# A change to a kernel

A Trainium2 kernel in Tile. Each change is traced through the code before it is run; then its result is given, and at the end why.

## The inputs

From the reference program:

~~~python
D_MODEL = 2048
BATCH = 1
SEQ = 256
DEPTH = 1
ATT_HEAD_DIM = 64
ATT_Q_HEADS = 16
ATT_KV_HEADS = 4
ATT_GROUP = ATT_Q_HEADS // ATT_KV_HEADS
WINDOW = 128
ATT_BLOCK = WINDOW
ATT_WIDTH = ATT_Q_HEADS * ATT_HEAD_DIM
KV_WIDTH = ATT_KV_HEADS * ATT_HEAD_DIM
POOL_WINDOWS = (2, 4, 8, 16)
POOL_GROUPS = len(POOL_WINDOWS)
POOL_WIDTH = D_MODEL // 2
POOL_GROUP_DIM = POOL_WIDTH // POOL_GROUPS
D_INNER = D_MODEL
SSM_HEAD_DIM = 64
SSM_HEADS = D_INNER // SSM_HEAD_DIM
SSM_GROUPS = 4
HEADS_PER_GROUP = SSM_HEADS // SSM_GROUPS
D_STATE = 128
CONV_K = 4
CHUNK = 128
CONV_CH = D_INNER + 2 * SSM_GROUPS * D_STATE
N_BRANCH = 3
D_FF = -(-8 * D_MODEL // (3 * 256)) * 256
EPS = 1e-6
IN_WIDTHS = (ATT_WIDTH, KV_WIDTH, KV_WIDTH, POOL_WIDTH, D_INNER, CONV_CH, SSM_HEADS, N_BRANCH * D_MODEL)
IN_COLS = sum(IN_WIDTHS)
kernel_name = 'hybrid_gated_swa_pool_ssd_block'
_drawn_inputs = setup_inputs
def setup_inputs(seed: int = 0) -> dict:
    key = jax.random.key(seed)
    ks = jax.random.split(key, 24)
    f32 = jnp.float32
    def nrm(k, shape, scale):
        return jax.random.normal(k, shape, f32) * scale
    dt0 = jnp.exp(jax.random.uniform(ks[6], (DEPTH, SSM_HEADS), f32, np.log(1e-3), np.log(1e-1)))
    dt_bias = dt0 + jnp.log(-jnp.expm1(-dt0))
    a_log = jnp.log(jax.random.uniform(ks[7], (DEPTH, SSM_HEADS), f32, 1.0, 16.0))
    return {
        'x': nrm(ks[0], (BATCH, SEQ, D_MODEL), 1.0),
        'ln1_w': 1.0 + nrm(ks[1], (DEPTH, D_MODEL), 0.05),
        'w_in': nrm(ks[2], (DEPTH, D_MODEL, IN_COLS), D_MODEL ** -0.5),
        'attn_sink': nrm(ks[3], (DEPTH, ATT_Q_HEADS), 0.5),
        'conv_w': nrm(ks[4], (DEPTH, CONV_K, CONV_CH), CONV_K ** -0.5),
        'conv_b': nrm(ks[5], (DEPTH, CONV_CH), 0.02),
        'dt_bias': dt_bias,
        'a_log': a_log,
        'd_skip': 1.0 + nrm(ks[8], (DEPTH, SSM_HEADS), 0.1),
        'ssm_norm_w': 1.0 + nrm(ks[9], (DEPTH, D_INNER), 0.05),
        'pool_w': nrm(ks[10], (DEPTH, POOL_GROUPS, POOL_GROUP_DIM, POOL_GROUP_DIM), POOL_GROUP_DIM ** -0.5),
        'pool_scale': 1.0 + nrm(ks[11], (DEPTH, POOL_WIDTH), 0.1),
        'w_attn_br': nrm(ks[12], (DEPTH, ATT_WIDTH, D_MODEL), ATT_WIDTH ** -0.5),
        'w_pool_br': nrm(ks[13], (DEPTH, POOL_WIDTH, D_MODEL), POOL_WIDTH ** -0.5),
        'w_ssm_br': nrm(ks[14], (DEPTH, D_INNER, D_MODEL), D_INNER ** -0.5),
        'w_out': nrm(ks[15], (DEPTH, D_MODEL, D_MODEL), D_MODEL ** -0.5),
        'ln2_w': 1.0 + nrm(ks[16], (DEPTH, D_MODEL), 0.05),
        'w_gate_up': nrm(ks[17], (DEPTH, D_MODEL, 2 * D_FF), D_MODEL ** -0.5),
        'w_down': nrm(ks[18], (DEPTH, D_FF, D_MODEL), D_FF ** -0.5),
        'final_w': 1.0 + nrm(ks[19], (D_MODEL,), 0.05),
    }
def setup_inputs(seed=0):
    import zlib
    import numpy as np
    out = dict(_drawn_inputs(seed))
    spreads = {}
    factors = {'attn_sink': 8.0, 'conv_b': 4.188}
    for name, (base, spread) in spreads.items():
        noise = np.random.default_rng([zlib.crc32(name.encode()), seed]).standard_normal(out[name].shape)
        drawn = base * np.exp(spread * noise) if base else spread * noise
        out[name] = __import__('jax').numpy.asarray(drawn.astype(out[name].dtype))
    for name, factor in factors.items():
        out[name] = (out[name] * factor).astype(out[name].dtype)
    return out
~~~

## The kernel

This version passes the check below.

~~~python
from collections import deque
from contextlib import ExitStack
import numpy as np
import concourse.bass as bass
import concourse.tile as tile
from concourse import mybir
from concourse._compat import with_exitstack
F32 = mybir.dt.float32
F32R = mybir.dt.float32r
AF = mybir.ActivationFunctionType
ALU = mybir.AluOpType
AX = mybir.AxisListType
P = 128
D = 2048
SEQ = 256
T = SEQ // P
EPS = 1e-6
KD = D // P
HD = 64
KVH = 4
QG = 4
C_Q = 0
C_K = 1024
C_V = 1280
C_U = 1536
C_Z = 2560
C_XBC = 4608
C_DT = 7680
C_G = 7712
NB = 512
POOL_WINDOWS = (2, 4, 8, 16)
PADW = 16
SSM_HEADS = 32
GROUPS = 4
HPG = 8
DFF = 5632
FB = DFF // NB
FF_PARTS = (range(0, 4), range(4, 8), range(8, FB))
NEG = -1e30
K_LE = 0
K_GT = 128
K_MC = 256
K_MP = 384
K_IV = 512
K_N = K_IV + 4 * PADW
def constants():
    c = np.zeros((P, K_N), np.float32)
    r = np.arange(P)
    c[:, K_LE:K_LE + P] = r[:, None] <= r[None, :]
    c[:, K_GT:K_GT + P] = r[:, None] > r[None, :]
    c[:, K_MC:K_MC + P] = np.where(r[None, :] > r[:, None], 0.0, NEG)
    c[:, K_MP:K_MP + P] = np.where(r[None, :] <= r[:, None], 0.0, NEG)
    for g, w in enumerate(POOL_WINDOWS):
        n = np.minimum(np.arange(PADW) + 1, w).astype(np.float32)
        c[:, K_IV + g * PADW:K_IV + (g + 1) * PADW] = np.float32(1.0) / n
    return np.concatenate([np.eye(P, dtype=np.float32), c], axis=1)
@with_exitstack
def hybrid_block(ctx: ExitStack, tc: tile.TileContext, ins, out):
    nc = tc.nc
    pe, dve, act, pool, sp = nc.tensor, nc.vector, nc.scalar, nc.gpsimd, nc.sync
    const = ctx.enter_context(tc.tile_pool(name="const", bufs=1))
    wpool = ctx.enter_context(tc.tile_pool(name="wpool", bufs=1))
    work = ctx.enter_context(tc.tile_pool(name="work", bufs=1))
    small = ctx.enter_context(tc.tile_pool(name="small", bufs=1))
    ps_acc = ctx.enter_context(tc.tile_pool(name="ps_acc", bufs=4, space=bass.MemoryType.PSUM))
    ps_tr = ctx.enter_context(tc.tile_pool(name="ps_tr", bufs=2, space=bass.MemoryType.PSUM))
    ps_sm = ctx.enter_context(tc.tile_pool(name="ps_sm", bufs=2, space=bass.MemoryType.PSUM))
    def k4(shape, dt=F32, name="k4"):
        return work.tile([P, *shape], dt, tag="k4", name=name, bufs=25)
    def k2(shape, dt=F32, name="k2", tag="k2", bufs=6):
        return work.tile([P, *shape], dt, tag=tag, name=name, bufs=bufs)
    def k1(shape, dt=F32, name="k1", tag="k1", bufs=6):
        return work.tile([P, *shape], dt, tag=tag, name=name, bufs=bufs)
    def tiny(shape, name, bufs=2):
        return small.tile([P, *shape], F32, tag=name, name=name, bufs=bufs)
    def acc():
        return ps_acc.tile([P, NB], F32, tag="acc", name="acc")
    def tr():
        return ps_tr.tile([P, NB], F32, tag="tr", name="tr")
    def sm():
        return ps_sm.tile([P, NB], F32, tag="sm", name="sm")
    def bc(ap, shape):
        while ap.ndim < len(shape):
            ap = ap.unsqueeze(ap.ndim)
        return ap.broadcast_to(shape)
    tasks = deque()
    def side(n=1):
        for _ in range(min(n, len(tasks))):
            tasks.popleft()()
    def split(src, hi, lo, scale=None):
        if scale is None:
            act.copy(hi, src)
            dve.tensor_tensor(lo, src, hi.bitcast(F32), ALU.subtract)
        else:
            act.activation(hi, src, AF.Copy, scale=scale)
            dve.scalar_tensor_tensor(lo, src, scale, hi.bitcast(F32), ALU.mult, ALU.subtract)
    def weights(loads, shape):
        raw = wpool.tile([P, *shape], F32, tag="raw", name="raw", bufs=3)
        for to, src in loads:
            sp.dma_start(to(raw), src)
        n, cols = shape
        parts = []
        for h in range(2):
            a, b = h * (n // 2), (h + 1) * (n // 2)
            hi = wpool.tile([P, b - a, cols], F32R, tag="whi", name="whi", bufs=4)
            lo = wpool.tile([P, b - a, cols], F32R, tag="wlo", name="wlo", bufs=4)
            split(raw[:, a:b], hi, lo)
            parts.append((a, b, hi, lo))
        return parts
    def rows(w, k0, n, c0, cols):
        return w[k0 * P:(k0 + n) * P, c0:c0 + cols].rearrange("(k p) c -> p k c", p=P)
    class Parts:
        def __init__(self, n, name):
            self.t = [
                (k4([4, SEQ], F32R, f"{name}_hi"), k4([4, SEQ], F32R, f"{name}_lo")) for _ in range(n // 4)
            ]
        def hi(self, k):
            return self.t[k // 4][0][:, k % 4, :]
        def lo(self, k):
            return self.t[k // 4][1][:, k % 4, :]
        def two(self, k):
            hi, lo = self.t[k // 4]
            return hi[:, k % 4:k % 4 + 2, :], lo[:, k % 4:k % 4 + 2, :]
    def three(o, xh, xl, yh, yl, first, last):
        pe.matmul(o, lhsT=xh, rhs=yh, start=first, stop=False)
        pe.matmul(o, lhsT=xh, rhs=yl, start=False, stop=False)
        pe.matmul(o, lhsT=xl, rhs=yh, start=False, stop=last)
    def tokens_block(a, nk, loads_of, cols, before=None):
        accs = [acc() for _ in range(T)]
        step = 8 if cols <= 256 else 4
        for i in range(0, nk, step):
            n = min(step, nk - i)
            if before is not None:
                before(i)
            for s, e, hi, lo in weights(loads_of(i, n), [n, cols]):
                for t in range(T):
                    tok = slice(t * P, (t + 1) * P)
                    for j in range(e - s):
                        k = i + s + j
                        three(
                            accs[t][:, :cols], a.hi(k)[:, tok], a.lo(k)[:, tok], hi[:, j, :], lo[:, j, :],
                            k == 0, k == nk - 1,
                        )
                side()
        return accs
    def plain_loads(w, k0, c0, cols):
        return lambda i, n: [(lambda r: r[:, :, :], rows(w, k0 + i, n, c0, cols))]
    def channels_block(a, loads_of):
        accs = [acc() for _ in range(2)]
        for i in range(0, KD, 8):
            for s, e, hi, lo in weights(loads_of(i), [8, 256]):
                for j in range(e - s):
                    k = i + s + j
                    for c in range(2):
                        wh, wl = hi[:, j, c * P:(c + 1) * P], lo[:, j, c * P:(c + 1) * P]
                        three(accs[c][:, :SEQ], wh, wl, a.hi(k), a.lo(k), k == 0, k == KD - 1)
                side()
        return accs
    def plain_loads_c(w, c0):
        return lambda i: [(lambda r: r[:, :, :], rows(w, i, 8, c0, 256))]
    w_in = ins["w_in"][0]
    x_in = ins["x"][0].rearrange("(t p) c -> p t c", p=P)
    ones = const.tile([P, P], F32, name="ones")
    pool.memset(ones, 1.0)
    warm = sm()
    for _ in range(9):
        pe.matmul(warm[:, :P], lhsT=ones, rhs=ones, start=True, stop=True)
    ident = const.tile([P, P], F32, name="ident")
    cst = const.tile([P, K_N], F32, name="cst")
    xs4 = [k4([T, NB], F32, "x") for _ in range(4)]
    vec = k2([2, P], F32, name="vec")
    r0 = 0
    VEC = {}
    for name, n in (("ln2_w", 16), ("ssm_norm_w", 16), ("pool_scale", 8), ("conv_b", 24)):
        VEC[name] = r0, n
        r0 += n
    n_vec = r0
    def vec_load(name):
        a, n = VEC[name]
        pool.dma_start(vec[a:a + n, 0, :], ins[name][0].rearrange("(a c) -> a c", c=P))
    act.dma_start(ident, ins["cst"][:, :P])
    ln1 = k2([P], F32, "ln1")
    sp.dma_start(ln1[:KD, :], ins["ln1_w"][0].rearrange("(a c) -> a c", c=P))
    sp.dma_start(xs4[0], x_in[:, :, 0:NB])
    act.activation(tiny([1], "junk1"), ones[:, :1], AF.Square)
    vecs = const.tile([P, n_vec + 96], F32, name="vecs")
    vt = sm()
    ln1c = const.tile([P, KD], F32, name="ln1c")
    pe.transpose(vt[:, :KD], ln1[:KD, :], ident[:KD, :KD])
    dve.tensor_copy(ln1c, vt[:, :KD])
    def vcol(name, i):
        return vecs[:, VEC[name][0] + i:VEC[name][0] + i + 1]
    def convw(tap, i):
        c = n_vec + tap * 24 + i
        return vecs[:, c:c + 1]
    def rsqrt(ss, n, shape, name, more=EPS):
        v = tiny(shape, f"{name}_v", 1)
        r = tiny(shape, f"{name}_r", 1)
        q = tiny(shape, f"{name}_q", 1)
        dve.tensor_scalar(v, ss, 1.0 / n, more, ALU.mult, ALU.add)
        act.activation(r, v, AF.Sqrt)
        dve.reciprocal(r, r)
        dve.tensor_tensor(q, r, r, ALU.mult)
        dve.tensor_tensor(q, q, v, ALU.mult)
        dve.tensor_scalar(q, q, -0.5, 1.5, ALU.mult, ALU.add)
        dve.tensor_tensor(r, r, q, ALU.mult)
        return r
    def transposed(block, k0, dst, scale=None):
        for kk in range(0, 4, 2):
            p = tr().rearrange("p (k s) -> p k s", k=2)
            for k in range(2):
                for t in range(T):
                    pe.transpose(
                        p[:, k, t * P:(t + 1) * P], block[:, t, (kk + k) * P:(kk + k + 1) * P], ident
                    )
            if scale is None:
                hi, lo = dst.two(k0 + kk)
                split(p, hi, lo)
            else:
                for k in range(2):
                    kt = k0 + kk + k
                    split(p[:, k, :], dst.hi(kt), dst.lo(kt), scale(kt))
    def turn(block, k0, dst, scale=None):
        tt = k4([4, SEQ], F32, "tt")
        src = block.rearrange("p t (k j c) -> p t k j c", k=4, j=4)
        to = tt.rearrange("p k (t i s) -> p t k i s", t=T, i=4)
        def squares(rows_):
            for i in rows_:
                for j in range(4):
                    dve.transpose(to[32 * j:32 * j + 32, :, :, i, :], src[32 * i:32 * i + 32, :, :, j, :])
        def parts():
            if scale is None:
                hi, lo = dst.t[k0 // 4]
                split(tt, hi, lo)
            else:
                for k in range(4):
                    split(tt[:, k, :], dst.hi(k0 + k), dst.lo(k0 + k), scale(k0 + k))
        return [lambda: squares((0, 1)), lambda: squares((2, 3)), parts]
    h = Parts(KD, "h")
    ss1 = tiny([T, 4], "ss1", 1)
    def h_chunk(j):
        if j < 3:
            sp.dma_start(xs4[j + 1], x_in[:, :, (j + 1) * NB:(j + 2) * NB])
        transposed(xs4[j], 4 * j, h, lambda k: ln1c[:, k:k + 1])
        for t in range(T):
            junk = k2([NB], F32, "junk")
            if t:
                act.activation(junk, xs4[j][:, t, :], AF.Square, accum_out=ss1[:, t, j:j + 1])
            else:
                dve.scalar_tensor_tensor(
                    junk, xs4[j][:, t, :], 1.0, xs4[j][:, t, :], ALU.mult, ALU.mult, accum_out=ss1[:, t, j:j + 1]
                )
    le = cst[:, K_LE:K_LE + P]
    heads = const.tile([P, 3, SSM_HEADS], F32, name="heads")
    sink = const.tile([P, 16], F32, name="sink")
    nsink = const.tile([P, 16], F32, name="nsink")
    gt_r = const.tile([P, P], F32R, name="gt_r")
    rst = const.tile([P, SEQ], F32, name="rst")
    for name in ("ln2_w", "ssm_norm_w", "pool_scale", "conv_b"):
        vec_load(name)
    pool.dma_start(vec[:96, 1, :], ins["conv_w"][0].rearrange("k (a c) -> (k a) c", c=P))
    for i, name in enumerate(("dt_bias", "a_log", "d_skip")):
        pool.dma_start(heads[:, i, :], ins[name][0].partition_broadcast(P))
    pool.dma_start(sink, ins["attn_sink"][0].partition_broadcast(P))
    pool.dma_start(cst, ins["cst"][:, P:])
    def vdt_loads(i, n):
        return [
            (lambda r: r[:, :, 0:256], rows(w_in, i, n, C_V, 256)),
            (lambda r: r[:, :, 256:288], rows(w_in, i, n, C_DT, 32)),
        ]
    vdt = tokens_block(h, KD, vdt_loads, 288, lambda i: h_chunk(i // 4))
    ssum1 = tiny([T], "ssum1", 1)
    dve.tensor_reduce(ssum1, ss1, AX.X, ALU.add)
    rstd1 = rsqrt(ssum1, D, [T], "rs1")
    diag = k2([T, P], F32, "diag")
    for t in range(T):
        dve.tensor_scalar(diag[:, t, :], ident, rstd1[:, t:t + 1], None, ALU.mult)
    rp = sm()
    pe.matmul(rp[:, :SEQ], lhsT=ones, rhs=diag.rearrange("p a b -> p (a b)"), start=True, stop=True)
    dve.tensor_copy(rst, rp[:, :SEQ])
    v = work.tile([P, T, 256], F32, tag="v", name="v", bufs=1)
    dt_in = tiny([T, SSM_HEADS], "dt_in", 1)
    for t, a in enumerate(vdt):
        act.mul(v[:, t, :], a[:, 0:256], rstd1[:, t:t + 1])
        dve.scalar_tensor_tensor(
            dt_in[:, t, :], a[:, 256:288], rstd1[:, t:t + 1], heads[:, 0, :], ALU.mult, ALU.add
        )
    hs = [T, SSM_HEADS]
    dt = tiny(hs, "dt", 1)
    dta = tiny(hs, "dta", 1)
    dta_hi = small.tile([P, *hs], F32R, tag="dta_hi", name="dta_hi", bufs=1)
    dta_lo = tiny(hs, "dta_lo", 1)
    dec = tiny([2, SSM_HEADS], "dec", 1)
    def times():
        e_ = tiny(hs, "sp_e", 1)
        s_ = tiny(hs, "sp_s", 1)
        s2 = tiny(hs, "sp_s2", 1)
        pl = tiny(hs, "sp_p", 1)
        dve.scalar_tensor_tensor(e_, dt_in, -1.0, dt_in, ALU.mult, ALU.min)
        first = act.activation(e_, e_, AF.Exp)
        with tc.issue_after(first.ins):
            ea = const.tile([P, SSM_HEADS], F32, name="ea")
            act.activation(ea, heads[:, 1, :], AF.Exp)
        dve.tensor_scalar(s_, e_, 2.0, None, ALU.add)
        dve.reciprocal(s_, s_)
        dve.tensor_tensor(s_, s_, e_, ALU.mult)
        dve.tensor_tensor(s2, s_, s_, ALU.mult)
        top = 19
        dve.tensor_scalar(pl, s2, 2.0 / top, 2.0 / (top - 2), ALU.mult, ALU.add)
        for m in range(top - 4, 0, -2):
            dve.tensor_tensor(pl, pl, s2, ALU.mult)
            dve.tensor_scalar(pl, pl, 2.0 / m, None, ALU.add)
        dve.tensor_tensor(pl, pl, s_, ALU.mult)
        done = dve.scalar_tensor_tensor(dt, dt_in, 0.0, pl, ALU.max, ALU.add)
        dve.scalar_tensor_tensor(dta, dt, -1.0, ea.unsqueeze(1).broadcast_to([P, *hs]), ALU.mult, ALU.mult)
        dve.tensor_copy(dta_hi, dta)
        dve.tensor_tensor(dta_lo, dta, dta_hi.bitcast(F32), ALU.subtract)
        with tc.issue_after(done.ins):
            dve.tensor_scalar(nsink, sink, -1.0, None, ALU.mult)
            dve.tensor_copy(gt_r, cst[:, K_GT:K_GT + P])
    def times_sums():
        cs = sm()
        pe.matmul(cs[:, :SSM_HEADS], lhsT=le, rhs=dta[:, 1, :], start=True, stop=True)
        pe.matmul(
            cs[:, SSM_HEADS:2 * SSM_HEADS], lhsT=cst[:, K_GT:K_GT + P], rhs=dta[:, 0, :], start=True, stop=True
        )
        act.activation(dec.rearrange("p a b -> p (a b)"), cs[:, :2 * SSM_HEADS], AF.Exp)
    def vec_turn():
        vt2 = sm()
        pe.transpose(vt2[:, :n_vec], vec[:n_vec, 0, :], ident[:n_vec, :n_vec])
        pe.transpose(vt2[:, P:P + 96], vec[:96, 1, :], ident[:96, :96])
        dve.tensor_copy(vecs[:, :n_vec], vt2[:, :n_vec])
        dve.tensor_copy(vecs[:, n_vec:], vt2[:, P:P + 96])
    tasks.extend((times, vec_turn, *[lambda: None] * 5, times_sums))
    kT = [k1([SEQ], F32, "kT", "tk", 16) for _ in range(KVH)]
    qT = [k1([SEQ], F32, "qT", "tk", 16) for _ in range(8)]
    for c, a in enumerate(channels_block(h, plain_loads_c(w_in, C_K))):
        for n in range(2):
            half = slice(n * HD, (n + 1) * HD)
            for to in range(2):
                dve.tensor_tensor(
                    kT[2 * c + n][to * HD:(to + 1) * HD, :], a[half, :SEQ], rst[half, :], ALU.mult
                )
    for b in range(4):
        for c, a in enumerate(channels_block(h, plain_loads_c(w_in, C_Q + 256 * b))):
            dve.scalar_tensor_tensor(qT[2 * b + c], a[:, :SEQ], HD ** -0.5, rst, ALU.mult, ALU.mult)
    att = Parts(8, "att")
    att_s, att_p = {}, {}
    def att_scores(j):
        for n in range(T):
            nk = n + 1
            keys = slice(0, SEQ) if n else slice(0, P)
            w = nk * P
            S = k4([QG, w], F32, "S")
            att_s[j, n] = S
            mask = cst[:, K_MC:K_MC + SEQ] if n else cst[:, K_MP:K_MP + P]
            Sv = S.rearrange("p (i two) k -> p two i k", two=2)
            for par in range(2):
                half = slice(par * HD, (par + 1) * HD)
                p = tr()
                for i in range(2):
                    pe.matmul(
                        p[:, i * w:(i + 1) * w],
                        lhsT=qT[2 * j + i][half, n * P:(n + 1) * P],
                        rhs=kT[j][half, keys],
                        start=True,
                        stop=True,
                    )
                dve.tensor_tensor(
                    Sv[:, par],
                    p[:, :2 * w].rearrange("p (h k) -> p h k", h=2),
                    mask.unsqueeze(1).broadcast_to([P, 2, w]),
                    ALU.add,
                )
            nm = tiny([QG], "nm")
            den = tiny([QG], "den")
            es = tiny([QG], "es")
            dve.tensor_reduce(nm, S, AX.X, ALU.max, negate=True)
            dve.tensor_tensor(nm, nm, nsink[:, 4 * j:4 * j + 4], ALU.min)
            dve.tensor_tensor(es, sink[:, 4 * j:4 * j + 4], nm, ALU.add)
            for i in range(QG):
                act.activation(
                    S[:, i, :], S[:, i, :], AF.Exp, bias=nm[:, i:i + 1], accum_out=den[:, i:i + 1]
                )
            act.activation(es, es, AF.Exp)
            dve.tensor_tensor(den, den, es, ALU.add)
            dve.reciprocal(den, den)
            dve.tensor_tensor(S, S, bc(den, [P, QG, w]), ALU.mult)
    def att_turn(j, n):
        for s in range(n + 1):
            p = tr()
            for i in range(QG):
                pe.transpose(p[:, i * P:(i + 1) * P], att_s[j, n][:, i, s * P:(s + 1) * P], ident)
            pt = k2([QG, P], F32, "pt")
            (act.copy if s else dve.tensor_copy)(pt.rearrange("p a b -> p (a b)"), p)
            att_p[j, n, s] = pt.rearrange("p (i two) q -> p two i q", two=2)
    def att_values(j):
        o = sm()
        ov = o.rearrange("p (i s) -> p i s", i=2)
        for n in range(T):
            for par in range(2):
                for s in range(n + 1):
                    pe.matmul(
                        ov[par * HD:(par + 1) * HD, :, n * P:(n + 1) * P],
                        lhsT=v[:, s, j * HD:(j + 1) * HD],
                        rhs=att_p[j, n, s][:, par],
                        start=s == 0,
                        stop=s == n,
                    )
        hi, lo = att.two(2 * j)
        split(ov, hi, lo)
    tasks.append(lambda: att_scores(0))
    for j in range(KVH):
        if j + 1 < KVH:
            tasks.append(lambda j=j: att_scores(j + 1))
        tasks.append(lambda j=j: (att_turn(j, 0), att_turn(j, 1)))
        tasks.append(lambda j=j: att_values(j))
    def conv(a, ci, dst):
        x = k1([SEQ], F32, "cx", "cv", 4)
        c = k1([SEQ], F32, "cv", "cv", 4)
        dve.tensor_tensor(x, a[:, :SEQ], rst, ALU.mult)
        act.activation(c, x, AF.Identity, scale=convw(3, ci), bias=vcol("conv_b", ci))
        for tap in (2, 1, 0):
            d = 3 - tap
            dve.scalar_tensor_tensor(
                c[:, d:], x[:, :SEQ - d], convw(tap, ci), c[:, d:], ALU.mult, ALU.add
            )
        act.activation(dst, c, AF.Silu)
    BT, CT = [], []
    for b in range(4):
        for c, a in enumerate(channels_block(h, plain_loads_c(w_in, C_XBC + D + 256 * b))):
            d = k1([SEQ], F32, "bcT", "tk", 16)
            conv(a, 16 + 2 * b + c, d)
            (BT if b < 2 else CT).append(d)
    mix = {}
    def mix_decays(c, g):
        dd = []
        for part in (dta_hi, dta_lo):
            d = k4([HPG, P], F32R, "dd")
            dve.tensor_tensor(
                d,
                le.unsqueeze(1).broadcast_to([P, HPG, P]),
                bc((part.bitcast(F32) if part.dtype == F32R else part)[:, c, g * HPG:(g + 1) * HPG], [P, HPG, P]),
                ALU.mult,
            )
            dd.append(d)
        mix[c, g] = dd
    def mix_product(c, g):
        tok = slice(c * P, (c + 1) * P)
        p = sm()
        pe.matmul(p[:, :P], lhsT=BT[g][:, tok], rhs=CT[g][:, tok], start=True, stop=True)
        cb = k1([P], F32, "cb", "cb", 2)
        dve.tensor_tensor(cb, p[:, :P], le, ALU.mult)
        mt = k4([HPG, P], F32, "mt")
        for hh in range(0, HPG, 4):
            p = sm()
            for i, d in enumerate(mix[c, g]):
                pe.matmul(p, lhsT=gt_r, rhs=d[:, hh:hh + 4, :], start=i == 0, stop=i == 1)
            m_ = mt[:, hh:hh + 4, :]
            act.activation(m_, p.rearrange("p (a b) -> p a b", a=4), AF.Exp)
            dve.tensor_tensor(m_, m_, cb.unsqueeze(1).broadcast_to([P, 4, P]), ALU.mult)
        mix[c, g] = mt
    bnat = k2([GROUPS, P], F32, "bnat", "bnat", 1)
    def b_turn():
        p = tr()
        for g in range(GROUPS):
            pe.transpose(p[:, g * P:(g + 1) * P], BT[g][:, :P], ident)
        act.copy(bnat.rearrange("p a b -> p (a b)"), p)
    ys = []
    hv = [P, HPG, HD]
    xdts, sts = {}, {}
    def heads_of(ap):
        return ap.rearrange("p (h d) -> p h d", h=HPG)
    def ssd_turn(c, g, xT):
        y = ys[g]
        p = tr()
        for i in range(4):
            pe.transpose(p[:, i * P:(i + 1) * P], xT[i][:, c * P:(c + 1) * P], ident)
        yv = heads_of(y[:, c, :])
        act.copy(y[:, c, :], p)
        xdt = xdts[c, g] = k2([HPG, HD], F32, "xdt")
        dve.tensor_tensor(xdt, yv, bc(dt[:, c, g * HPG:(g + 1) * HPG], hv), ALU.mult)
        pool.tensor_tensor(yv, yv, bc(heads[:, 2, g * HPG:(g + 1) * HPG], hv), ALU.mult)
    def ssd_diag(c, g):
        p = sm()
        xdt, mt = xdts[c, g], mix[c, g]
        for i in range(HPG):
            pe.matmul(p[:, i * HD:(i + 1) * HD], lhsT=mt[:, i, :], rhs=xdt[:, i, :], start=True, stop=True)
        dve.tensor_tensor(ys[g][:, c, :], p, ys[g][:, c, :], ALU.add)
        if c == 0:
            dve.tensor_tensor(xdt, xdt, bc(dec[:, 1, g * HPG:(g + 1) * HPG], hv), ALU.mult)
    def ssd_state(g):
        p = sm()
        pe.matmul(p, lhsT=bnat[:, g, :], rhs=xdts[0, g].rearrange("p a b -> p (a b)"), start=True, stop=True)
        st = sts[g] = k2([NB], F32, "st")
        act.copy(st, p)
    def ssd_off(g):
        p = sm()
        pe.matmul(p, lhsT=CT[g][:, P:], rhs=sts[g], start=True, stop=True)
        off = k2([HPG, HD], F32, "off")
        dve.tensor_tensor(off, heads_of(p), bc(dec[:, 0, g * HPG:(g + 1) * HPG], hv), ALU.mult)
        yv = heads_of(ys[g][:, 1, :])
        pool.tensor_tensor(yv, yv, off, ALU.add)
    tasks.append(b_turn)
    for g in range(GROUPS):
        for c in range(T):
            tasks.append(lambda c=c, g=g: mix_decays(c, g))
            tasks.append(lambda c=c, g=g: mix_product(c, g))
        xT = []
        for b in range(2):
            for c, a in enumerate(channels_block(h, plain_loads_c(w_in, C_XBC + 512 * g + 256 * b))):
                d = k1([SEQ], F32, "xT", "xT", 4)
                conv(a, 4 * g + 2 * b + c, d)
                xT.append(d)
        ys.append(k4([T, NB], F32, "y"))
        for c in range(T):
            tasks.append(lambda c=c, g=g, xT=xT: ssd_turn(c, g, xT))
        tasks.append(lambda g=g: ssd_diag(0, g))
        tasks.append(lambda g=g: (ssd_diag(1, g), ssd_state(g)))
        tasks.append(lambda g=g: ssd_off(g))
    m4 = []
    def gate(br, j):
        sg = k4([T, NB], F32, "sg")
        for t, a in enumerate(tokens_block(h, KD, plain_loads(w_in, 0, C_G + br * D + j * NB, NB), NB)):
            act.activation(sg[:, t, :], a, AF.Sigmoid, scale=rstd1[:, t:t + 1])
        return sg
    def branch(br, j, a_parts, w, sg):
        if br == 0:
            m4.append(k4([T, NB], F32, "m"))
        nk = w.shape[0] // P
        for t, a in enumerate(tokens_block(a_parts, nk, plain_loads(w, 0, j * NB, NB), NB)):
            if br == 0:
                dve.tensor_tensor(m4[j][:, t, :], a, sg[:, t, :], ALU.mult)
            else:
                dve.tensor_tensor(sg[:, t, :], a, sg[:, t, :], ALU.mult)
                (dve if j == 3 else pool).tensor_tensor(m4[j][:, t, :], m4[j][:, t, :], sg[:, t, :], ALU.add)
    for j in range(4):
        sg = gate(0, j)
        branch(0, j, att, ins["w_attn_br"][0], sg)
    side(len(tasks))
    po = Parts(8, "po")
    def pool_mix(pair):
        pw = ins["pool_w"][0].rearrange("g (c p) d -> p (g c) d", p=P)
        g0 = pair[0][0]
        w2 = weights([(lambda r: r[:, :, :], pw[:, 2 * g0:2 * g0 + 4])], [4, 256])
        for (g, mhi, mlo), (_, _, wh, wl) in zip(pair, w2):
            p = sm().rearrange("p (k s) -> p k s", k=2)
            for d in range(2):
                cols = slice(d * P, (d + 1) * P)
                for c in range(2):
                    three(p[:, d, :], wh[:, c, cols], wl[:, c, cols], mhi[:, c, :], mlo[:, c, :], c == 0, c == 1)
            for d in range(2):
                k = 2 * g + d
                split(p[:, d, :], po.hi(k), po.lo(k), vcol("pool_scale", k))
    pair = []
    for g, win in enumerate(POOL_WINDOWS):
        U = k4([2, PADW + SEQ], F32, "U")
        pool.memset(U[:, :, :PADW], 0.0)
        for c, a in enumerate(channels_block(h, plain_loads_c(w_in, C_U + 256 * g))):
            dve.tensor_tensor(U[:, c, PADW:], a[:, :SEQ], rst, ALU.mult)
        src, sh = U, 1
        while sh < win:
            s = k4([2, PADW + SEQ], F32, "Us")
            lo_ = 2 * sh - 1
            pool.tensor_tensor(s[:, :, lo_:], src[:, :, lo_:], src[:, :, lo_ - sh:PADW + SEQ - sh], ALU.add)
            src, sh = s, 2 * sh
        mx = k2([2, SEQ], F32, "mx")
        sv = src[:, :, PADW:]
        dve.scalar_tensor_tensor(mx, sv, 1.0 / win, U[:, :, PADW:], ALU.mult, ALU.subtract)
        fx = tiny([2, PADW], "fx")
        iv = cst[:, K_IV + g * PADW:K_IV + (g + 1) * PADW].unsqueeze(1).broadcast_to([P, 2, PADW])
        dve.tensor_tensor(fx, sv[:, :, :PADW], iv, ALU.mult)
        dve.tensor_tensor(mx[:, :, :PADW], fx, U[:, :, PADW:2 * PADW], ALU.subtract)
        hi, lo = k2([2, SEQ], F32R, "mx_hi"), k2([2, SEQ], F32R, "mx_lo")
        split(mx, hi, lo)
        pair.append((g, hi, lo))
        if g % 2:
            tasks.extend((*[lambda: None] * 4, lambda pair=pair: pool_mix(pair)))
            pair = []
    sg_pool = [gate(1, 0)]
    side(len(tasks))
    for j in range(4):
        if j:
            sg_pool.append(gate(1, j))
        branch(1, j, po, ins["w_pool_br"][0], sg_pool[j])
    ssg = tiny([T, GROUPS], "ssg", 1)
    ssm = Parts(KD, "ssm")
    for g in range(GROUPS):
        for t, a in enumerate(tokens_block(h, KD, plain_loads(w_in, 0, C_Z + g * NB, NB), NB)):
            sz = k2([NB], F32, "sz")
            act.activation(sz, a, AF.Silu, scale=rstd1[:, t:t + 1])
            dve.tensor_tensor(ys[g][:, t, :], ys[g][:, t, :], sz, ALU.mult)
            junk = k2([NB], F32, "junk")
            act.activation(junk, ys[g][:, t, :], AF.Square, accum_out=ssg[:, t, g:g + 1])
        def finish(g=g):
            rstd = rsqrt(ssg[:, :, g], NB, [T], "rsg")
            for t in range(T):
                dve.tensor_scalar(ys[g][:, t, :], ys[g][:, t, :], rstd[:, t:t + 1], None, ALU.mult)
        tasks.append(finish)
        tasks.extend(turn(ys[g], 4 * g, ssm, lambda k: vcol("ssm_norm_w", k)))
    sg_ssm = [gate(2, j) for j in range(2)]
    side(len(tasks))
    for j in range(4):
        branch(2, j, ssm, ins["w_ssm_br"][0], sg_ssm[j])
        if j + 2 < 4:
            sg_ssm.append(gate(2, j + 2))
        if j == 1:
            mp = Parts(KD, "mp")
            for i in range(2):
                tasks.extend(turn(m4[i], 4 * i, mp))
        elif j > 1:
            tasks.extend(turn(m4[j], 4 * j, mp))
    x2 = []
    for j in range(4):
        xj = k4([T, NB], F32, "x2")
        sp.dma_start(xj, x_in[:, :, j * NB:(j + 1) * NB])
        x2.append(xj)
    ss2 = tiny([T, 4], "ss2", 1)
    x2p = Parts(KD, "x2p")
    for j in range(4):
        for t, a in enumerate(tokens_block(mp, KD, plain_loads(ins["w_out"][0], 0, j * NB, NB), NB)):
            dve.tensor_tensor(x2[j][:, t, :], a, x2[j][:, t, :], ALU.add)
            junk = k2([NB], F32, "junk")
            act.activation(junk, x2[j][:, t, :], AF.Square, accum_out=ss2[:, t, j:j + 1])
        tasks.extend(turn(x2[j], 4 * j, x2p, lambda k: vcol("ln2_w", k)))
    ssum2 = tiny([T], "ssum2", 1)
    dve.tensor_reduce(ssum2, ss2, AX.X, ALU.add)
    rstd2 = rsqrt(ssum2, D, [T], "rs2")
    wgu, wd = ins["w_gate_up"][0], ins["w_down"][0]
    fw = [k1([256], F32, "fw", "tk", 16) for _ in range(8)]
    for i, f_ in enumerate(fw):
        sp.dma_start(f_, ins["final_w"][i * 256:(i + 1) * 256].partition_broadcast(P))
    ss3 = tiny([T, 4], "ss3", 1)
    def down(j, c0, cols, i, accs):
        for t, a in enumerate(accs):
            x_ = x2[j][:, t, c0:c0 + cols]
            dve.tensor_tensor(x_, a[:, :cols], x_, ALU.add)
            if i is not None:
                junk = k2([cols], F32, "junk")
                act.activation(junk, x_, AF.Square, accum_out=ss3[:, t, i:i + 1])
                for c in range(c0, c0 + cols, 256):
                    dve.tensor_tensor(
                        x2[j][:, t, c:c + 256], x2[j][:, t, c:c + 256], fw[(j * NB + c) // 256], ALU.mult
                    )
    for some in FF_PARTS:
        f = Parts(4 * len(some), "f")
        for i, b in enumerate(some):
            a_ = k4([T, NB], F32, "ff")
            for t, a in enumerate(tokens_block(x2p, KD, plain_loads(wgu, 0, b * NB, NB), NB)):
                act.activation(a_[:, t, :], a, AF.Silu, scale=rstd2[:, t:t + 1])
            if b == FB - 1:
                act.activation(tiny([1], "junk1"), a_[:, 1, :1], AF.Square)
                act.activation(tiny([1], "junk1"), rstd2[:, :1], AF.Sqrt)
            for t, a in enumerate(tokens_block(x2p, KD, plain_loads(wgu, 0, DFF + b * NB, NB), NB)):
                dve.scalar_tensor_tensor(
                    a_[:, t, :], a, rstd2[:, t:t + 1], a_[:, t, :], ALU.mult, ALU.mult
                )
            tasks.extend(turn(a_, 4 * i, f))
        k0, nk = 4 * some[0], 4 * len(some)
        last = some[-1] == FB - 1
        for j in range(3 if last else 4):
            down(j, 0, NB, j if last else None, tokens_block(f, nk, plain_loads(wd, k0, j * NB, NB), NB))
    down(3, 0, 256, 3, tokens_block(f, nk, plain_loads(wd, k0, 3 * NB, 256), 256))
    wl = []
    for i in range(0, nk, 8):
        n = min(8, nk - i)
        raw = wpool.tile([P, n, 256], F32, tag="raw", name="raw", bufs=3)
        sp.dma_start(raw, rows(wd, k0 + i, n, 3 * NB + 256, 256))
        for b in range(0, n, 4):
            hi, lo = k4([4, 256], F32R, "wl_hi"), k4([4, 256], F32R, "wl_lo")
            split(raw[:, b:b + 4], hi, lo)
            wl.append((hi, lo))
    part = tiny([T], "part", 1)
    dve.tensor_reduce(part, ss3, AX.X, ALU.add)
    dve.tensor_scalar(part, part, 1.0 / D, EPS, ALU.mult, ALU.add)
    out_v = out[0].rearrange("(t p) c -> p t c", p=P)
    for t in range(T):
        tok = slice(t * P, (t + 1) * P)
        o = acc()[:, :256]
        for k in range(nk):
            hi, lo = wl[k // 4]
            three(o, f.hi(k)[:, tok], f.lo(k)[:, tok], hi[:, k % 4, :], lo[:, k % 4, :], k == 0, k == nk - 1)
        x_ = x2[3][:, t, 256:]
        dve.tensor_tensor(x_, o, x_, ALU.add)
        junk = k2([256], F32, "junk")
        ss = tiny([1], "ss_last")
        dve.scalar_tensor_tensor(junk, x_, 1.0, x_, ALU.mult, ALU.mult, accum_out=ss)
        rstd = rsqrt(ss, D, [1], "rs3", part[:, t:t + 1])
        for j in range(4):
            if j == 3:
                dve.scalar_tensor_tensor(x_, x_, rstd, fw[7], ALU.mult, ALU.mult)
                act.mul(x2[j][:, t, :256], x2[j][:, t, :256], rstd)
            elif j == 1:
                act.mul(x2[j][:, t, :], x2[j][:, t, :], rstd)
            else:
                dve.tensor_scalar(x2[j][:, t, :], x2[j][:, t, :], rstd, None, ALU.mult)
            sp.dma_start(out_v[:, t, j * NB:(j + 1) * NB], x2[j][:, t, :])
_INS = [
    "x", "ln1_w", "w_in", "attn_sink", "conv_w", "conv_b", "dt_bias", "a_log", "d_skip", "ssm_norm_w",
    "pool_w", "pool_scale", "w_attn_br", "w_pool_br", "w_ssm_br", "w_out", "ln2_w", "w_gate_up", "w_down",
    "final_w",
]
def kernel(**inputs):
    import concourse.bacc as bacc
    from concourse.bass_utils import run_bass_kernel_spmd
    nc = bacc.Bacc("TRN2", target_bir_lowering=False, num_devices=1)
    arrays, aps = {}, {}
    given = {name: np.ascontiguousarray(inputs[name]) for name in _INS}
    given["cst"] = constants()
    for name, a in given.items():
        arrays[f"in_{name}_dram"] = a
        aps[name] = nc.dram_tensor(f"in_{name}_dram", a.shape, mybir.dt.from_np(a.dtype), kind="ExternalInput").ap()
    out = nc.dram_tensor("out_0_dram", (1, SEQ, D), F32, kind="ExternalOutput").ap()
    with tile.TileContext(nc) as tc:
        hybrid_block(tc, aps, out)
    r = run_bass_kernel_spmd(nc, [arrays], core_ids=[0])
    return r.results[0]["out_0_dram"]
~~~

## The check

Each version is built for the chip and then run in the instruction-level simulator with its race detector on. The run must end, and the outputs must be finite and agree with the reference within bounds. A version can fail by a data race, a semaphore race, a deadlock, NaN or inf, wrong values, a read of memory that it has not written, or a refusal by the build. The simulator fills memory that was never written with NaN and refuses most reads of bytes that still belong to an earlier tile. Tile gives a tile its slot at its first write; tiles of one tag take their slots in the order in which the code first writes them, while other ready work may be reordered; a deadlock over slots is found when the kernel is built.

## Change 1, to the kernel above

~~~diff
--- before.py
+++ after.py
@@ -35,6 +35,7 @@
 HPG = 8
 DFF = 5632
 FB = DFF // NB
+SHARE = 1.4 / 1024
 FF_PARTS = (range(0, 4), range(4, 8), range(8, FB))
 NEG = -1e30
 K_LE = 0
@@ -84,9 +85,21 @@
             ap = ap.unsqueeze(ap.ndim)
         return ap.broadcast_to(shape)
     tasks = deque()
-    def side(n=1):
-        for _ in range(min(n, len(tasks))):
-            tasks.popleft()()
+    spare = [0.0]
+    def later(fn, cost=0.0):
+        tasks.append((fn, cost))
+    def pause(cost):
+        tasks.append((lambda: None, cost))
+    def side(share):
+        spare[0] = min(spare[0] + share, 4.0)
+        if tasks and spare[0] > 0:
+            fn, cost = tasks.popleft()
+            spare[0] -= cost
+            fn()
+    def finish_tasks():
+        while tasks:
+            tasks.popleft()[0]()
+        spare[0] = 0.0
     def split(src, hi, lo, scale=None):
         if scale is None:
             act.copy(hi, src)
@@ -141,7 +154,7 @@
                             accs[t][:, :cols], a.hi(k)[:, tok], a.lo(k)[:, tok], hi[:, j, :], lo[:, j, :],
                             k == 0, k == nk - 1,
                         )
-                side()
+                side((e - s) * cols * SHARE)
         return accs
     def plain_loads(w, k0, c0, cols):
         return lambda i, n: [(lambda r: r[:, :, :], rows(w, k0 + i, n, c0, cols))]
@@ -154,7 +167,7 @@
                     for c in range(2):
                         wh, wl = hi[:, j, c * P:(c + 1) * P], lo[:, j, c * P:(c + 1) * P]
                         three(accs[c][:, :SEQ], wh, wl, a.hi(k), a.lo(k), k == 0, k == KD - 1)
-                side()
+                side((e - s) * 256 * SHARE)
         return accs
     def plain_loads_c(w, c0):
         return lambda i: [(lambda r: r[:, :, :], rows(w, i, 8, c0, 256))]
@@ -235,7 +248,9 @@
             else:
                 for k in range(4):
                     split(tt[:, k, :], dst.hi(k0 + k), dst.lo(k0 + k), scale(k0 + k))
-        return [lambda: squares((0, 1)), lambda: squares((2, 3)), parts]
+        later(lambda: squares((0, 1)), 2.0)
+        later(lambda: squares((2, 3)), 2.0)
+        later(parts, 1.2)
     h = Parts(KD, "h")
     ss1 = tiny([T, 4], "ss1", 1)
     def h_chunk(j):
@@ -331,7 +346,10 @@
         pe.transpose(vt2[:, P:P + 96], vec[:96, 1, :], ident[:96, :96])
         dve.tensor_copy(vecs[:, :n_vec], vt2[:, :n_vec])
         dve.tensor_copy(vecs[:, n_vec:], vt2[:, P:P + 96])
-    tasks.extend((times, vec_turn, *[lambda: None] * 5, times_sums))
+    later(times, 4.0)
+    later(vec_turn, 0.3)
+    pause(9.0)
+    later(times_sums)
     kT = [k1([SEQ], F32, "kT", "tk", 16) for _ in range(KVH)]
     qT = [k1([SEQ], F32, "qT", "tk", 16) for _ in range(8)]
     for c, a in enumerate(channels_block(h, plain_loads_c(w_in, C_K))):
@@ -386,35 +404,38 @@
             dve.tensor_tensor(den, den, es, ALU.add)
             dve.reciprocal(den, den)
             dve.tensor_tensor(S, S, bc(den, [P, QG, w]), ALU.mult)
-    def att_turn(j, n):
-        for s in range(n + 1):
-            p = tr()
-            for i in range(QG):
-                pe.transpose(p[:, i * P:(i + 1) * P], att_s[j, n][:, i, s * P:(s + 1) * P], ident)
-            pt = k2([QG, P], F32, "pt")
-            (act.copy if s else dve.tensor_copy)(pt.rearrange("p a b -> p (a b)"), p)
-            att_p[j, n, s] = pt.rearrange("p (i two) q -> p two i q", two=2)
+    def att_turn(j, n, rows_):
+        if rows_[0] == 0:
+            att_p[j, n] = k4([n + 1, QG, P], F32, "pt")
+        src = att_s[j, n].rearrange("p h (s b k) -> p h s b k", s=n + 1, b=4)
+        to = att_p[j, n].rearrange("p s h (a q) -> p h s a q", a=4)
+        for i in rows_:
+            for b in range(4):
+                dve.transpose(to[32 * b:32 * b + 32, :, :, i, :], src[32 * i:32 * i + 32, :, :, b, :])
     def att_values(j):
         o = sm()
         ov = o.rearrange("p (i s) -> p i s", i=2)
         for n in range(T):
+            pt = att_p[j, n].rearrange("p s (i two) q -> p s two i q", two=2)
             for par in range(2):
                 for s in range(n + 1):
                     pe.matmul(
                         ov[par * HD:(par + 1) * HD, :, n * P:(n + 1) * P],
                         lhsT=v[:, s, j * HD:(j + 1) * HD],
-                        rhs=att_p[j, n, s][:, par],
+                        rhs=pt[:, s, par],
                         start=s == 0,
                         stop=s == n,
                     )
         hi, lo = att.two(2 * j)
         split(ov, hi, lo)
-    tasks.append(lambda: att_scores(0))
+    later(lambda: att_scores(0), 6.5)
     for j in range(KVH):
         if j + 1 < KVH:
-            tasks.append(lambda j=j: att_scores(j + 1))
-        tasks.append(lambda j=j: (att_turn(j, 0), att_turn(j, 1)))
-        tasks.append(lambda j=j: att_values(j))
+            later(lambda j=j: att_scores(j + 1), 6.5)
+        later(lambda j=j: att_turn(j, 0, (0, 1, 2, 3)), 3.2)
+        later(lambda j=j: att_turn(j, 1, (0, 1)), 2.7)
+        later(lambda j=j: att_turn(j, 1, (2, 3)), 2.7)
+        later(lambda j=j: att_values(j), 0.6)
     def conv(a, ci, dst):
         x = k1([SEQ], F32, "cx", "cv", 4)
         c = k1([SEQ], F32, "cv", "cv", 4)
@@ -471,13 +492,14 @@
     xdts, sts = {}, {}
     def heads_of(ap):
         return ap.rearrange("p (h d) -> p h d", h=HPG)
-    def ssd_turn(c, g, xT):
-        y = ys[g]
-        p = tr()
-        for i in range(4):
-            pe.transpose(p[:, i * P:(i + 1) * P], xT[i][:, c * P:(c + 1) * P], ident)
-        yv = heads_of(y[:, c, :])
-        act.copy(y[:, c, :], p)
+    def ssd_turn(g, xT, rows_):
+        src = xT.rearrange("p k (c j t) -> p c k j t", c=T, j=4)
+        to = ys[g].rearrange("p c (k i s) -> p c k i s", k=4, i=4)
+        for i in rows_:
+            for j in range(4):
+                dve.transpose(to[32 * j:32 * j + 32, :, :, i, :], src[32 * i:32 * i + 32, :, :, j, :])
+    def ssd_x(c, g):
+        yv = heads_of(ys[g][:, c, :])
         xdt = xdts[c, g] = k2([HPG, HD], F32, "xdt")
         dve.tensor_tensor(xdt, yv, bc(dt[:, c, g * HPG:(g + 1) * HPG], hv), ALU.mult)
         pool.tensor_tensor(yv, yv, bc(heads[:, 2, g * HPG:(g + 1) * HPG], hv), ALU.mult)
@@ -501,23 +523,25 @@
         dve.tensor_tensor(off, heads_of(p), bc(dec[:, 0, g * HPG:(g + 1) * HPG], hv), ALU.mult)
         yv = heads_of(ys[g][:, 1, :])
         pool.tensor_tensor(yv, yv, off, ALU.add)
-    tasks.append(b_turn)
+    later(b_turn)
     for g in range(GROUPS):
-        for c in range(T):
-            tasks.append(lambda c=c, g=g: mix_decays(c, g))
-            tasks.append(lambda c=c, g=g: mix_product(c, g))
-        xT = []
+        xT = k4([4, SEQ], F32, "xT")
         for b in range(2):
             for c, a in enumerate(channels_block(h, plain_loads_c(w_in, C_XBC + 512 * g + 256 * b))):
-                d = k1([SEQ], F32, "xT", "xT", 4)
-                conv(a, 4 * g + 2 * b + c, d)
-                xT.append(d)
-        ys.append(k4([T, NB], F32, "y"))
-        for c in range(T):
-            tasks.append(lambda c=c, g=g, xT=xT: ssd_turn(c, g, xT))
-        tasks.append(lambda g=g: ssd_diag(0, g))
-        tasks.append(lambda g=g: (ssd_diag(1, g), ssd_state(g)))
-        tasks.append(lambda g=g: ssd_off(g))
+                conv(a, 4 * g + 2 * b + c, xT[:, 2 * b + c, :])
+            spare[0] -= 3.4
+        def start(g=g, xT=xT):
+            ys.append(k4([T, NB], F32, "y"))
+            ssd_turn(g, xT, (0, 1))
+        later(start, 2.7)
+        later(lambda g=g: mix_decays(0, g), 2.3)
+        later(lambda g=g, xT=xT: ssd_turn(g, xT, (2, 3)), 2.7)
+        later(lambda g=g: mix_product(0, g), 1.4)
+        later(lambda g=g: (mix_decays(1, g), ssd_x(0, g)), 2.9)
+        later(lambda g=g: (mix_product(1, g), ssd_x(1, g)), 2.0)
+        later(lambda g=g: ssd_diag(0, g), 1.2)
+        later(lambda g=g: (ssd_diag(1, g), ssd_state(g)), 0.6)
+        later(lambda g=g: ssd_off(g), 0.6)
     m4 = []
     def gate(br, j):
         sg = k4([T, NB], F32, "sg")
@@ -537,7 +561,7 @@
     for j in range(4):
         sg = gate(0, j)
         branch(0, j, att, ins["w_attn_br"][0], sg)
-    side(len(tasks))
+    finish_tasks()
     po = Parts(8, "po")
     def pool_mix(pair):
         pw = ins["pool_w"][0].rearrange("g (c p) d -> p (g c) d", p=P)
@@ -575,10 +599,11 @@
         split(mx, hi, lo)
         pair.append((g, hi, lo))
         if g % 2:
-            tasks.extend((*[lambda: None] * 4, lambda pair=pair: pool_mix(pair)))
+            pause(9.0)
+            later(lambda pair=pair: pool_mix(pair), 2.4)
             pair = []
     sg_pool = [gate(1, 0)]
-    side(len(tasks))
+    finish_tasks()
     for j in range(4):
         if j:
             sg_pool.append(gate(1, j))
@@ -596,10 +621,10 @@
             rstd = rsqrt(ssg[:, :, g], NB, [T], "rsg")
             for t in range(T):
                 dve.tensor_scalar(ys[g][:, t, :], ys[g][:, t, :], rstd[:, t:t + 1], None, ALU.mult)
-        tasks.append(finish)
-        tasks.extend(turn(ys[g], 4 * g, ssm, lambda k: vcol("ssm_norm_w", k)))
+        later(finish, 1.5)
+        turn(ys[g], 4 * g, ssm, lambda k: vcol("ssm_norm_w", k))
     sg_ssm = [gate(2, j) for j in range(2)]
-    side(len(tasks))
+    finish_tasks()
     for j in range(4):
         branch(2, j, ssm, ins["w_ssm_br"][0], sg_ssm[j])
         if j + 2 < 4:
@@ -607,9 +632,9 @@
         if j == 1:
             mp = Parts(KD, "mp")
             for i in range(2):
-                tasks.extend(turn(m4[i], 4 * i, mp))
+                turn(m4[i], 4 * i, mp)
         elif j > 1:
-            tasks.extend(turn(m4[j], 4 * j, mp))
+            turn(m4[j], 4 * j, mp)
     x2 = []
     for j in range(4):
         xj = k4([T, NB], F32, "x2")
@@ -622,7 +647,7 @@
             dve.tensor_tensor(x2[j][:, t, :], a, x2[j][:, t, :], ALU.add)
             junk = k2([NB], F32, "junk")
             act.activation(junk, x2[j][:, t, :], AF.Square, accum_out=ss2[:, t, j:j + 1])
-        tasks.extend(turn(x2[j], 4 * j, x2p, lambda k: vcol("ln2_w", k)))
+        turn(x2[j], 4 * j, x2p, lambda k: vcol("ln2_w", k))
     ssum2 = tiny([T], "ssum2", 1)
     dve.tensor_reduce(ssum2, ss2, AX.X, ALU.add)
     rstd2 = rsqrt(ssum2, D, [T], "rs2")
@@ -655,7 +680,7 @@
                 dve.scalar_tensor_tensor(
                     a_[:, t, :], a, rstd2[:, t:t + 1], a_[:, t, :], ALU.mult, ALU.mult
                 )
-            tasks.extend(turn(a_, 4 * i, f))
+            turn(a_, 4 * i, f)
         k0, nk = 4 * some[0], 4 * len(some)
         last = some[-1] == FB - 1
         for j in range(3 if last else 4):
~~~

### Trace

1. Hunks in order.
 - `SHARE` is a new constant.
 - `side(share)` now earns credit into `spare[0]`, capped at 4.0. It pops at most one task per call, and only when credit is positive. `later`, `pause` and `finish_tasks` are new.
 - `tokens_block` and `channels_block` pass a share.
 - `turn` queues its own three tasks.
 - `times` and `vec_turn` get costs, with a pause between them and `times_sums`.
 - `att_turn` uses DVE 32x32 transposes into one `k4` tile `pt` instead of PE, `tr` and `k2`. `att_values` reads `pt[:, s, par]`.
 - Attention tasks get costs.
 - `ssd_turn` uses DVE transposes from a `k4` tile `xT`. `ssd_x` is split out, `start` makes `ys`, and `spare[0] -= 3.4` stands inside `for b`.
 - Full drains become `finish_tasks()`. The pool, ssm, mp, x2p and ff callers are adapted.

2. Transpose index check. In `att_turn`, `src[32*i:..., :, :, b, :]` holds queries 32i.. by keys 32b... The output goes to partitions 32b.. and query block i of `to`. Both views are ordered p, h, s, 32, and `S` of width `(n+1)*128` splits into `s`, `b=4`, 32. Each 32x32 block is transposed and its place is swapped, which gives the full transpose. VectorE transposes 32x32 blocks SBUF to SBUF, as the Trainium skill states. `ssd_turn` sends channel block i, token block j to partitions 32j, `k*128+32i` of the y row, so it also maps correctly. Each instruction has one tensor input, so the two-input quadrant hazard does not arise.

3. Do the early tasks still precede their readers? The share of one channels call is 4*256*1.4/1024 = 1.4, so a block of four calls earns 5.6. A 512-column token call is 2*512*1.4/1024 = 1.4 as well. During vdt the queue is empty and credit climbs to the 4.0 cap.
 - K block: call 1 runs `times` (4 to 0). Call 2 runs `vec_turn` (1.1). Call 3 takes the pause (2.5 to -6.5). Call 4 gives -5.1.
 - Q block 0: -3.7, -2.3, -0.9, then 0.5 runs `times_sums`.
 - `vecs` is written in the K block, ahead of the first `conv`. `nsink` and `gt_r` come with `times`. Credit then refills to 4.0 by the end of Q.

4. Do the attention tasks precede their readers? The queue is sc0, sc1, t00, t01a, t01b, val0, sc2, t10, t11a, t11b, val1, sc3, t20, t21a, t21b, val2, t30, t31a, t31b, val3. Costs are 6.5 for scores, 3.2, 2.7 and 2.7 for turns, 0.6 for values.
 BC blocks, 16 calls:
 - 1: 4.0, sc0, -2.5. 2: -1.1. 3: 0.3, sc1, -6.2. 4 to 7: up to -0.6.
 - 8: 0.8, t00, -2.4. 10: 0.4, t01a, -2.3. 12: 0.5, t01b, -2.2.
 - 14: 0.6, val0, about 0. 15: 1.4, sc2, -5.1. 16: -3.7.

5. The SSD blocks lose 3.4 after each `b`, so the net is 2.2 per block.
 - g0 b0: 0.5 at call 3, t10, then -1.3 and after the charge -4.7. g0 b1: 0.9 at call 4, t11a, -1.8, charged to -5.2.
 - g1 b0: 0.4 at call 4, t11b, charged to -5.7. g1 b1: ends -0.1, charged to -3.5.
 - g2 b0: call 3 at 0.7 runs val1 (0.1), call 4 at 1.5 runs sc3 (-5.0), charged to -8.4. g2 b1: charged to -6.2.
 - g3 b0: ends -0.6, charged to -4.0. g3 b1: call 3 at 0.2 runs t20 (-3.0), then -1.6, charged to -5.0.
 Five tasks short of finished: t21a, t21b, val2, then the three turns and val3 of head group 3. That is seven, correcting the count just given.

6. `gate(0, 0)`, eight calls from -5.0: -3.6, -2.2, -0.8, then 0.6 runs t21a (-2.1). Next -0.7, then 0.7 runs t21b (-2.0), -0.6, and 0.8 runs val2 (0.2). Still queued: t30, t31a, t31b, val3. No drain stands between this and `branch(0, j, att, ...)`. The drain `finish_tasks()` comes only after the whole `for j in range(4)` loop.

7. `branch(0, 0)`: `w_attn_br` has 1024 rows, so `nk` is 8 and the step is 4, in halves of 2.
 - k 0,1 are read, then side: 1.6, t30, -1.6.
 - k 2,3, side: -0.2.
 - k 4,5, side: 1.2, t31a, -1.5.
 - k 6,7 are read by `a.hi(k)[:, tok]`, `a.lo(k)[:, tok]`.
 The only writer of k = 6,7 is `att_values(3)` through `att.two(2 * j)`, and t31b and val3 are still queued. Could Tile reorder the later write ahead? It takes dependencies from code order, so the later `split` becomes a write after that read. The old queue popped one task per call and finished 12 attention tasks inside the 16 BC calls, so this hole is new.

8. What lies in those bytes? `att.t[1]` has its slot since val2 wrote k = 4,5 in it; halves `[:, 2:4, :]` are unwritten. The slot is one of the 25 `k4` slots, holding either the fill or an earlier tile's data such as `x` or `S`. Either way the matmul reads bytes that its tile never wrote.

9. Could a slot deadlock come first, at the build? At the densest part of the later SSD tasks, `k4` holds h 8, att 4, xT plus y 4, m up to 4, sg 1, mt 1, dd 2, second mt 1: 25 of 25. A next `start` adds one y before its xT is freed, at most 22, and dd makes at most 24. It fits.
 Tag `tk`: the 20th tile, the last `bcT`, takes `kT[3]`'s slot, released by sc3, which is traced in g2. sc3 needs `qT`, `kT`, `tr` and S slots; none of the earlier `k4` writes needs `CT[3]`. The stalled Silu holds one `cv` slot of 4, so later convs continue. No cycle shows.

10. Remaining places. `mix` and `ssd` tasks all end by the first `finish_tasks()`, and `ys` is consumed after it. `po` is drained before its branch. For the ssm, `finish_tasks` follows the two gates. These close, though mp, x2p and f depend on credit: x2p's last turn meets an 11.2 gate-up block that reads `x2p` k = 12..15 only late, a place of the same kind as step 7 but later in the program.

11. Weighing: the build looks feasible, and the certain fault is the first attention branch reading `att` k = 6,7 before `att_values(3)` is issued. It holds on every schedule, since the code order itself is wrong. The forecast is a read of never-written or stale tile bytes, met ahead of any NaN in an output.

Verdict before the run: it reads memory that it has not written, or goes out of bounds (chance of passing: 4 in 100).

### Result

The version read memory that it had not written, or went out of bounds.

~~~text
RuntimeError: Attempt to read data for sbuf tensor att_hi_1057 (id: 141) accessed memory that's potentially conflicting with
  - pt_1500 (line 70, id: 197)
~~~

## Trying a fix

Step 7 found this fault: `branch(0, 0)` reads `att` before `att_values(3)` is issued. Tile `att_hi_1057` (id 141) is likely the second high half; its unwritten part still belongs to `pt_1500` (line 70, id 197). The values must be issued first.

~~~diff
--- before.py
+++ after.py
@@ -365,4 +365,5 @@
     att = Parts(8, "att")
     att_s, att_p = {}, {}
+    att_done = []
     def att_scores(j):
         for n in range(T):
@@ -429,4 +430,5 @@
         hi, lo = att.two(2 * j)
         split(ov, hi, lo)
+        att_done.append(j)
     later(lambda: att_scores(0), 6.5)
     for j in range(KVH):
@@ -561,4 +563,8 @@
     for j in range(4):
         sg = gate(0, j)
+        while len(att_done) < KVH:
+            fn, cost = tasks.popleft()
+            spare[0] -= cost
+            fn()
         branch(0, j, att, ins["w_attn_br"][0], sg)
     finish_tasks()
~~~

All four `att_values` calls now precede the first branch. The four forced tasks still charge 9.2, so SSD work moves by about one call. `k4` holds 21 during them and peaks at 25 of 25 later. The last turns for `mp`, `x2p` and `f` start from credit 4.0 and end within three calls, before their tiles are read. A hidden slot cycle or a later fault remains the risk, and it looks small. Chance of passing: 86 in 100.

The patched version passed the check.

The run confirms that issuing `att_values(3)` before the first branch closes the fault; the patched version was not run on a chip. This is a cure: the writes now precede the reads in code order. "`k4` holds 21 during them" is false: `S` for (3, 0) is free once t30 is done, so the most is 20. "Peaks at 25 of 25 later" is one too many: `m4[3]` is first written after all calls of `side` in `branch(0, 3)`, so at most three `m` tiles are held together with `sg`, `att` and the mix tiles, which makes 24. Given up is the spreading of four tasks over the calls that follow `gate(0, 0)`. No other place needs mending.

## Why change 1 failed

Dependencies follow code order: a write issued after a read cannot supply it. The only writer of `att` k = 6, 7 is `att_values(3)`, so it must be popped before `branch(0, 0)` reaches them.

Before the change nothing enforced this at the branch; the rate of one task per call did, with 12 attention tasks inside 16 BC calls. Paid credit removed that protection.

By the code, a chip would multiply stale bytes into `m4[0]`: wrong values (not run).

The trace in hindsight. The forecast was right, by the right cause, and step 7 decided it. Recounted, the credits agree: -3.7 after BC, -5.0 after SSD, 0.2 after the gate, -1.5 before the last read.

Step 5's "Five tasks short of finished" is false: seven remain, as its next sentence says. Step 9's "takes `kT[3]`'s slot" is a guess about slot choice; sc0 and sc1 already release six `tk` slots.

The run reached the simulator, so step 9's deadlock doubt is settled. Its "25 of 25" is one too many: no SSD task runs while four `m` tiles, `sg` and `att` are all held, so the most is 24. Step 10's "a place of the same kind" is no fault: x2p's last turn needs about three calls and k = 12 is read after six. The patched version keeps those lines.

To carry over. When a change alters how fast or in what order a task queue is popped, trace the pops (with paid credit, the balance, charges included) up to the first reader of each queued write, and require either that the writer has been popped or that a drain stands before that read.
